# A change to a kernel

A Trainium2 kernel in Tile. Each change is traced through the code before it is run; then its result is given, and at the end why.

## The inputs

From the reference program:

~~~python
D_MODEL = 1024
BATCH = 1
SEQ = 128
DEPTH = 2
DEC_BATCH = 1
DEC_SEQ = 1024
PAST_LEN = 128
GRID_W = 64
N_MIXERS = 2
N_A = (DEPTH + 1) // 2
N_B = DEPTH // 2
HG_HEADS = 8
HG_DK = D_MODEL // HG_HEADS
HG_DV = D_MODEL // HG_HEADS
SCAN_CHUNK = 64
MIX_CHUNK = 128
ROWS_PER_CHUNK = MIX_CHUNK // GRID_W
CM_GROUPS = 8
CM_GROUP_W = D_MODEL // CM_GROUPS
D_FF = 4 * D_MODEL
N_MOD = 6
EPS = 1e-6
kernel_name = "hybrid_hgrn2_chunkmlp_diffusion_step"
_first_inputs = setup_inputs
_narrow_inputs = setup_inputs
~~~

The reference program's inputs, by name, type and shape:

~~~text
x_prompt: float32 [1, 128, 1024]
x_sample: float32 [1, 1024, 1024]
state_hgrn: float32 [1, 1, 2, 8, 128, 128]
c: float32 [1, 1024]
c_ctx: float32 [1024]
ada_w: float32 [2, 1024, 6144]
ada_b: float32 [2, 6144]
norm_mix_g: float32 [2, 1024]
norm_mlp_g: float32 [2, 1024]
mlp_w1: float32 [2, 1024, 4096]
mlp_w2: float32 [2, 4096, 1024]
hgrn_w_in: float32 [1, 1024, 5120]
hgrn_lb_logits: float32 [2, 2, 1024]
hgrn_onorm_g: float32 [1, 8, 128]
hgrn_w_out: float32 [1, 1024, 1024]
cm_w_in: float32 [1, 1024, 2048]
cm_ln_g: float32 [1, 1024]
cm_ln_b: float32 [1, 1024]
cm_w_s: float32 [1, 8, 128, 128]
cm_b_s: float32 [1, 8, 128]
cm_w_out: float32 [1, 1024, 1024]
final_norm_g: float32 [1024]
~~~

## The kernel

This version passes the check below. Parts that the changes do not touch are left out, as marked.

~~~python
from contextlib import ExitStack
import concourse.bass as bass
import concourse.tile as tile
from concourse import mybir
from concourse._compat import with_exitstack
F32 = mybir.dt.float32
F32R = mybir.dt.float32r
U8 = mybir.dt.uint8
AF = mybir.ActivationFunctionType
ALU = mybir.AluOpType
PSUM = bass.MemoryType.PSUM
EPS = 1e-6
T = 1152
NC = 9
TB = 384
NTB = 3
KD = 8
# ... lines 18 to 24 left out
V_COND = 96
V_ADA_B = 112
V_COLS = 208
# ... lines 28 to 55 left out
):
    nc = tc.nc
    const = ctx.enter_context(tc.tile_pool(name="const", bufs=1))
    big = ctx.enter_context(tc.tile_pool(name="big", bufs=1))
    wpool = ctx.enter_context(tc.tile_pool(name="wpool", bufs=2))
    scr = ctx.enter_context(tc.tile_pool(name="scr", bufs=4))
    psum = ctx.enter_context(tc.tile_pool(name="psum", bufs=4, space=PSUM))
    vec_sb = const.tile([128, V_COLS], F32, name="vec_sb")
    nc.sync.dma_start(out=vec_sb, in_=vecs)
    id_sb = const.tile([128, 128], F32, name="id_sb")
    sel_sb = const.tile([128, 6], F32, name="sel_sb")
    pick = const.tile([128, 4], F32R, name="pick")
    mask_sb = const.tile([128, 5, 32], U8, name="mask_sb")
# ... lines 69 to 76 stand in the diff
    oml = const.tile([128, 16], F32, name="oml")
    lbm = const.tile([128, 16], F32, name="lbm")
# ... lines 79 to 88 stand in the diff
            t = big.tile([128, T], F32, tag="X", name=f"x{k}", bufs=KD)
            xtiles[k] = t
    def ptile(name):
        return big.tile([128, TB], F32R, tag="P", name=name, bufs=48)
    def stile(name, n=TB):
        return scr.tile([128, n], F32, tag="s", name=name)
    def zps(name):
        return psum.tile([128, TB], F32, tag="z", name=name)
    def gps(name):
        return psum.tile([128, TB], F32, tag="g", name=name, bufs=3)
    def ranges(j):
# ... lines 100 to 178 stand in the diff
            ah, al = act(k)
            nc.tensor.matmul(ps, wh(k), ah, start=(k == 0), stop=False)
            nc.tensor.matmul(ps, wh(k), al, start=False, stop=False)
            nc.tensor.matmul(ps, wl(k), ah, start=False, stop=(k == n - 1))
    def mm_k(ps, w, act):
        mm3(ps, lambda k: w[0][:, k, :], lambda k: w[1][:, k, :], act, KD)
    def mm_p(ps, w, n2, act):
        mm3(ps, lambda k: w[0][:, n2, k, :], lambda k: w[1][:, n2, k, :], act, 4)
    def split(dst_h, dst_l, src, eng):
        nc.scalar.activation(dst_h, src, AF.Copy)
        eng.tensor_tensor(out=dst_l, in0=src, in1=dst_h.bitcast(F32), op=ALU.subtract)
    def ada_vec(l, s0, per, load, bc_tile, part, junk_tile):
        n = 48 - s0
        todo = [(qt, g) for qt in range(4) for g in range(n // per)]
        ahead = [load(*t) for t in todo[:2 // per or 1]]
        bc = None
        for i, (qt, g) in enumerate(todo):
# ... lines 196 to 223 left out
            raw = wpool.tile([128, 4, 256], F32, tag="raw", name="adav", bufs=2)
# ... lines 225 to 229 left out
    def ada_vec1(pool):
        part = pool.tile([128, 48, 2], F32, name="part")
        def load(qt, s):
            raw = pool.tile([128, 1, 256], F32, tag="ada", name="adav", bufs=2)
            nc.sync.dma_start(out=raw, in_=ada_w1[qt, s])
            return raw
        def bc_tile():
            return pool.tile([128, 512], F32, tag="bc", name="bc", bufs=1)
        def junk_tile():
            return psum.tile([128, 256], F32, tag="g", name="junk", bufs=3)
        return ada_vec(1, 0, 1, load, bc_tile, part, junk_tile)
    def make_a(i, k0=0, k1=KD):
        l, sub = divmod(i, 2)
        sc = mod[:, l, 24 * sub + 8 + k0:24 * sub + 8 + k1, :]
        g0 = (V_NORM_MIX if sub == 0 else V_NORM_MLP) + 8 * l
        g = vec_sb[:, g0 + k0:g0 + k1].unsqueeze(2).to_broadcast([128, k1 - k0, 2])
        nc.vector.scalar_tensor_tensor(out=amod[:, i, k0:k1], in0=sc, scalar=1.0, in1=g, op0=ALU.add, op1=ALU.mult)
    accs = {}
    sq_pool = [scr, "s", 4]
# ... lines 249 to 255 stand in the diff
            p, tag, n = sq_pool
            sq = p.tile([128, TB], F32, tag=tag, name="sq", bufs=n)
            nc.scalar.activation(sq, xs, AF.Square)
            (eng or nc.gpsimd).tensor_tensor(out=accs[j], in0=accs[j], in1=sq, op=ALU.add)
    rstds = {}
    rq = {}
    n4 = TB // 4
    def rms_a(j):
        ss = psum.tile([128, n4], F32, tag="n", name="ss", bufs=1)
        acc = accs.pop(j)
        for b in range(4):
            nc.tensor.matmul(ss[32 * b:32 * b + 32], ones_d, acc[:, b * n4:(b + 1) * n4], start=True, stop=True)
        q = scr.tile([128, n4], F32, tag="rq", name="rq", bufs=1)
# ... lines 269 to 281 stand in the diff
    def norm_a(i, j, k):
        l, sub = divmod(i, 2)
        r = rstds[j]
        if k == KD - 1:
            rstds.pop(j)
        t = stile("nt")
        hh = ptile("hh")
        for a, b, c in ranges(j):
            sl = slice(j * TB + a, j * TB + b)
# ... lines 291 to 296 left out
    def norm_b(i, j, k, t, hh):
        l, sub = divmod(i, 2)
        hl = ptile("hl")
# ... lines 300 to 304 left out
    def norm_gen(i, j, fin=True, k0=0, k1=KD):
        if fin:
            if j not in rq:
                rms_a(j)
                yield
                yield
                yield
            rms_b(j)
            yield
        last = None
        for k in range(k0, k1):
            cur = norm_a(i, j, k)
            if last:
                norm_b(i, j, k - 1, *last)
                yield
            last = cur
        norm_b(i, j, k1 - 1, *last)
        yield
    def drain(g):
        for _ in g:
            pass
    def step(g):
        next(g, None)
    def hact(j):
        return lambda k: H[k, j]
    def resid(l, m, n, j, ps):
        for a, b, c in ranges(j):
            xs = xtiles[n][:, j * TB + a:j * TB + b]
            g = mod[:, l, 8 * m + n, c:c + 1]
            nc.vector.scalar_tensor_tensor(out=xs, in0=ps[:, a:b], scalar=g, in1=xs, op0=ALU.mult, op1=ALU.add)
    def qstep(queue):
        while queue:
            try:
                next(queue[0])
                return True
            except StopIteration:
                queue.pop(0)
        return False
    def qdrain(queue):
        while qstep(queue):
# ... lines 345 to 383 stand in the diff
        nc.vector.tensor_tensor(out=lbm, in0=l0, in1=l1, op=ALU.max)
        nc.vector.tensor_tensor(out=lb, in0=l0, in1=lbm, op=ALU.subtract)
        nc.vector.tensor_tensor(out=oml, in0=l1, in1=lbm, op=ALU.subtract)
        nc.scalar.activation(lb, lb, AF.Exp)
        nc.scalar.activation(oml, oml, AF.Exp)
        nc.vector.tensor_tensor(out=oml, in0=oml, in1=lb, op=ALU.add)
# ... lines 390 to 392 left out
        alloc_x()
        nc.sync.dma_start(out=sel_sb, in_=sel)
        nc.vector.tensor_copy(pick, sel_sb[:, 2:6])
        for k in range(KD):
            nc.sync.dma_start(out=xtiles[k][:, tbs(0)], in_=xT[k, :, tbs(0)])
# ... lines 398 to 403 stand in the diff
                    nc.sync.dma_start(out=raw, in_=ada_w[q, kp])
                    araw[q, kp] = raw
            def a_mm(q):
                ps = psum.tile([128, 512], F32, tag="g", name="adaps", bufs=3)
                for kk in range(KD):
# ... lines 409 to 441 left out
                    zp0[sect, j] = zps("zps")
# ... lines 443 to 498 left out
        with tc.tile_pool(name="gla", bufs=1, reuse_waits="tile") as gla:
# ... lines 500 to 511 left out
            def z_groups(h):
                st = {}
                def silu(dst):
                    def f(j, ps):
                        s = stile("sig")
                        nc.scalar.activation(s, ps, AF.Sigmoid)
                        nc.vector.tensor_tensor(out=dst[:, tbs(j)], in0=ps, in1=s, op=ALU.mult)
                    return f
                def vtok(vt):
                    def f(j, ps):
                        s = stile("vT")
                        nc.scalar.activation(s, ps, AF.Copy)
                        return lambda: vtr(vt, j, s)
# ... lines 525 to 531 left out
                    def f(j, ps):
                        Fs = F[:, d, tbs(j)]
                        nc.scalar.activation(Fs, ps, AF.Sigmoid)
                        nc.gpsimd.tensor_scalar(out=Fs, in0=Fs, scalar1=oml[:, 8 * d + h:8 * d + h + 1],
                                                scalar2=lb[:, 8 * d + h:8 * d + h + 1], op0=ALU.mult, op1=ALU.add)
                    return f
                evs = {}
                def begin(sect):
# ... lines 540 to 544 left out
                        og = big.tile([128, T], F32, tag="X", name=f"og{h}", bufs=KD)
# ... lines 546 to 554 left out
                    else:
                        if sect == 1:
                            st["F"] = gla.tile([128, 2, T], F32, tag="F", name="F")
# ... lines 558 to 565 left out
                for sect, j in seq:
                    if sect not in evs:
                        begin(sect)
                    w, ev = evs[sect]
                    if h == 0 and (sect, j) in zp0:
                        ps = zp0[sect, j]
# ... lines 572 to 577 stand in the diff
                    if (sect == 0 and j == 2 or sect == 4) if h == 0 else j == 0:
                        w_ahead()
                    yield st
                if post:
                    post()
            order = [(0, 0), (1, 2), (0, 1), (1, 1), (0, 2), (1, 0)]
            def gla_gen(h, st):
                q, F, vt, og = st["q"], st["F"], st["v"], st["og"]
                K = gla.tile([128, 2, T], F32, tag="K", name="K")
                Q = gla.tile([128, 2, T], F32, tag="Q", name="Q")
# ... lines 588 to 591 left out
                for j in range(NTB):
                    eng = nc.vector if h == 7 else nc.gpsimd
# ... lines 594 to 752 left out
            for h in range(8):
# ... lines 754 to 768 left out
                drain(prev)
                prev, cur = cur, gla_gen(h, st)
                step(cur)
            drain(ada)
            make_a(1)
            for h in range(1, 4):
                split_og(h, 2)
                nc.sync.dma_start(out=xtiles[h], in_=xT[h])
            for np_ in range(4):
                w = w_next()
# ... lines 779 to 784 stand in the diff
                        if j < 2 or n2 == 0 and np_ > 0 or np_ == 2:
                            step(cur)
                        if np_ == 1 and n2 == 0:
                            for h in range(4, 7):
                                split_og(h, j)
                            if j == 2:
                                for k in range(4, 7):
                                    nc.sync.dma_start(out=xtiles[k], in_=xT[k])
            drain(prev)
            drain(cur)
            for j in range(NTB):
                split_og(7, j)
# ... lines 797 to 806 stand in the diff
            def f(j):
# ... lines 808 to 873 stand in the diff
                qstep(pend)
            s_load(gm, 0)
            for half in range(2):
                ws = [w_next()]
                for c in range(NC):
                    j, o = divmod(c, 3)
                    ps = psum.tile([128, 512], F32, tag="z", name="vps")
                    for k in range(KD):
                        if len(ws) <= k // 2:
                            ws.append(w_next())
                        wh, wl = ws[k // 2]
                        ah = H[k, j][0][:, o * 128:(o + 1) * 128]
                        al = H[k, j][1][:, o * 128:(o + 1) * 128]
# ... lines 887 to 894 stand in the diff
                            qstep(pend)
                        if c == 2:
                            while len(pend) > 1:
                                qstep(pend)
                        if c == 5:
                            qdrain(pend)
# ... lines 901 to 924 left out
        def gmlp2(gm, v):
            US = {}
            c3 = "p (c t) -> p c t"
            def spatial(g, j, u, wsg, bias):
# ... lines 929 to 937 left out
                us = v[:, 3 * j:3 * j + 3, g * 128:(g + 1) * 128]
                nc.vector.tensor_tensor(out=us, in0=s.rearrange(c3, t=128), in1=u.rearrange(c3, t=128), op=ALU.mult)
            def us_split(g, j):
                uh = ptile("uh")
                ul = ptile("ul")
                src = v[:, 3 * j:3 * j + 3, g * 128:(g + 1) * 128]
                nc.scalar.activation(uh.rearrange(c3, t=128), src, AF.Copy)
                eng = nc.gpsimd if g % 4 == 3 else nc.vector
# ... lines 946 to 948 left out
            for g in range(8):
                w = w_next()
                wsg, bias = sw.pop(g)
                bsg = bias
                if g + 1 < 8:
                    s_load(gm, g + 1)
# ... lines 955 to 960 stand in the diff
                        w_ahead()
                        rps = psum.tile([128, 128], F32, tag="g", name="rowsum", bufs=3)
                        nc.tensor.matmul(rps, ones_h, wsg, start=True, stop=True)
                        nc.vector.scalar_tensor_tensor(out=bias, in0=rps, scalar=lnb[:, g:g + 1],
                                                       in1=bsg, op0=ALU.mult, op1=ALU.add)
# ... lines 966 to 969 left out
            def o_body(n, w, j):
                ps = zps("cops")
                mm_k(ps, w, lambda k: US[k, j])
                resid(1, 2, n, j, ps)
            for n in range(4):
# ... lines 975 to 980 stand in the diff
                        sq_step(0, n)
            ws = {}
            def t_body(i):
                def f(j):
# ... lines 985 to 995 stand in the diff
            v = gmlp(gm, pend)
            pend = gmlp2(gm, v)
        def final_gen(j):
            if j not in rq:
                rms_a(j)
                yield
                yield
                yield
            rms_b(j)
# ... lines 1005 to 1018 stand in the diff
        return np.ascontiguousarray(a)
    def cols(a):
        return a.reshape(-1, 128).T
    out = {}
    x = np.concatenate([i["x_prompt"][0], i["x_sample"][0]], axis=0)
# ... lines 1024 to 1057 left out
def kernel(**inputs):
# ... lines 1059 to 1063 left out
    args = [nc.dram_tensor(n, a.shape, mybir.dt.from_np(a.dtype), kind="ExternalInput").ap() for n, a in arrays.items()]
    for n, shape in _OUTS:
        args.append(nc.dram_tensor(n, shape, F32, kind="ExternalOutput").ap())
# ... lines 1067 to 1071 left out
~~~

## The check

Each version is built for the chip and then run in the instruction-level simulator with its race detector on. The run must end, and the outputs must be finite and agree with the reference within bounds. A version can fail by a data race, a semaphore race, a deadlock, NaN or inf, wrong values, a read of memory that it has not written, or a refusal by the build. The simulator fills memory that was never written with NaN and refuses most reads of bytes that still belong to an earlier tile. Tile gives a tile its slot at its first write; tiles of one tag take their slots in the order in which the code first writes them, while other ready work may be reordered; a deadlock over slots is found when the kernel is built. The race detector takes semaphore waits and drains, with what follows from them, as order. Queue order serves between TensorE's matmuls and transposes, except in the row-tile case below; on another engine it does not order a compute instruction's write after an earlier compute instruction's read, whatever the distance. It also counts as data races, when nothing orders them, two engines on one PSUM bank and 32-partition quadrant, reads included; two matmuls from different row tiles of one tiling mode into one bank and quadrant; and two Pool instructions in which different Q7 cores both read or both write the same 16 partitions, the cores being counted from each operand's start partition. A wait on an engine's compute instruction covers its earlier compute instructions. Most reads of SBUF or PSUM bytes last written under another tensor's name are refused, padding included.

## Change 1, to the kernel above

~~~diff
--- before.py
+++ after.py
@@ -69,8 +69,6 @@
     ones_d = const.tile([128, 32], F32, name="ones_d")
     ones_h = const.tile([128, 128], F32, name="ones_h")
     eps_sb = const.tile([128, 1], F32, name="eps_sb")
-    sc32 = const.tile([128, KD, 32], F32, name="sc32")
-    sgc = const.tile([128, KD, 2], F32, name="sgc")
     mod = const.tile([128, 2, 48, 2], F32, name="mod")
     amod = const.tile([128, 4, KD, 2], F32, name="amod")
     lb = const.tile([128, 16], F32, name="lb")
@@ -79,10 +77,6 @@
     nc.vector.memset(ones_d, 1.0 / 1024.0)
     nc.vector.memset(ones_h, 1.0 / 128.0)
     nc.vector.memset(eps_sb, EPS)
-    nc.vector.memset(sc32, 0.0)
-    conds = vec_sb[:, V_COND:V_COND + 16].rearrange("p (k c) -> p k c", c=2)
-    nc.scalar.activation(sgc, conds, AF.Sigmoid)
-    nc.vector.tensor_tensor(out=sc32[:, :, 0:2], in0=conds, in1=sgc, op=ALU.mult)
     xtiles = {}
     def alloc_x():
         for k in range(KD):
@@ -100,79 +94,170 @@
         return [(0, 128, 0), (128, TB, 1)] if j == 0 else [(0, TB, 1)]
     def tbs(j):
         return slice(j * TB, (j + 1) * TB)
-    specs = []
+    wsrc = []
+    items = []
+    uses = []
+    def add_load(src, shape):
+        wsrc.append([src, shape, None, None])
+        return len(wsrc) - 1
+    def add_item(kind, lids, arg, eng):
+        for i in lids:
+            if wsrc[i][2] is None:
+                wsrc[i][2] = len(items)
+            wsrc[i][3] = len(items)
+        items.append((kind, lids, arg, eng))
+    def plain(src, shape, eng):
+        uses.append(len(items))
+        add_item("plain", (add_load(src, shape),), None, eng)
     for h in range(8):
         for sect in (3, 0, 1, 2, 4) if h == 0 else (4, 3, 0, 1, 2):
-            specs.append((w_in[sect * 8 + h], [KD, 128], nc.gpsimd))
+            plain(w_in[sect * 8 + h], [KD, 128], nc.gpsimd)
     for part in range(2):
         for p in range(4):
-            specs.append((w_out[part, p], [2, 4, 128], nc.gpsimd))
+            plain(w_out[part, p], [2, 4, 128], nc.gpsimd)
+    W_SPLIT = ("A11", "A12", "S1", "S2", "S4", "S3", "A22")
     def mlp_specs(l):
-        for b in range(8):
-            for n in range(4):
-                specs.append((w1[l, 4 * b + n], [KD, 128], nc.gpsimd if b == 0 else nc.vector))
-            for p in range(4):
-                specs.append((w2[l, b, p], [2, 4, 128], nc.gpsimd if b == 7 else nc.vector))
+        for part in range(2):
+            engs = (SUM_ENG[part], LO_ENG[part])
+            for b in range(8):
+                pairs = [[add_load(w1[l, 4 * b + 2 * p + i], [KD, 128]) for i in range(2)] for p in range(2)]
+                tail = part == 1 and b == 7
+                down = [add_load(w2[l, b, p], [2, 4, 128]) for p in range(4)]
+                at = {}
+                def comb(p, names):
+                    for name in names:
+                        at[p, name] = len(items)
+                        add_item("comb", pairs[p], name, engs)
+                def unit(p):
+                    for n2 in range(1 if tail else 2):
+                        at["u", 2 * p + n2] = len(items)
+                        add_item("plain" if tail else "unit", (down[p],), n2, nc.gpsimd if tail else LO2_ENG[part])
+                comb(0, W_SPLIT[:6])
+                comb(1, W_SPLIT[:3])
+                comb(0, W_SPLIT[6:])
+                comb(1, W_SPLIT[3:6])
+                if tail:
+                    comb(1, W_SPLIT[6:])
+                for p in range(4):
+                    unit(p)
+                    if p == 0 and not tail:
+                        comb(1, W_SPLIT[6:])
+                uses.extend(at[p, n] for p, n in UP if not (tail and p == "u"))
+                if tail:
+                    uses.extend(at["u", 2 * p] for p in range(4))
+                else:
+                    uses.extend(at["u", n] for n in range(2, 8))
+    UP = [(0, n) for n in ("A11", "S1", "A12", "S2", "S4", "S3")] + [(1, "A11"), (1, "S1"), (0, "A22")]
+    UP += [(1, n) for n in ("A12", "S2", "S4", "S3")] + [("u", 0), ("u", 1), (1, "A22")]
+    SUM_ENG = (nc.gpsimd, nc.vector)
+    LO_ENG = (nc.vector, nc.vector)
+    LO2_ENG = (nc.vector, nc.vector)
     mlp_specs(0)
     for half in range(2):
         for kp in range(4):
-            specs.append((cw_v[half, kp], [2, 512], nc.gpsimd if half == 0 else nc.vector))
+            plain(cw_v[half, kp], [2, 512], nc.gpsimd if half == 0 else nc.vector)
     for g in range(8):
-        specs.append((cw_u[g], [KD, 128], nc.vector))
+        plain(cw_u[g], [KD, 128], nc.vector)
     for n in range(8):
-        specs.append((cw_out[n], [KD, 128], nc.vector if n < 4 else nc.gpsimd))
+        plain(cw_out[n], [KD, 128], nc.vector if n < 4 else nc.gpsimd)
     mlp_specs(1)
     wextra = []
-    wrot = [0]
     raws = {}
     whl = {}
-    wstate = {"load": 0, "split": 0, "use": 0}
+    sums = []
+    wst = {"load": 0, "split": 0, "use": 0}
+    slots = {"raw": 2, "wh": 2, "wl": 2, "whx": 0, "wlx": 0}
+    class Operand(list):
+        tags = ()
+    def wtile(tag, shape, dt, name):
+        pool = wextra[0] if tag[-1] == "x" else wpool
+        slots[tag] -= 1
+        return pool.tile([128] + shape, dt, tag=tag, name=name, bufs=2)
     def w_load():
-        i = wstate["load"]
-        if i >= len(specs):
-            return
-        src, shape, _ = specs[i]
-        raw = wpool.tile([128] + shape, F32, tag="raw", name="wraw", bufs=2)
+        i = wst["load"]
+        if i >= len(wsrc):
+            return False
+        src, shape, first, _ = wsrc[i]
+        tags = ["raw"]
+        if all(items[k][0] != "plain" for k in range(min(wst["split"], first), first + 1)):
+            tags.append("wh")
+        tags = [t for t in tags if slots[t]]
+        if not tags:
+            return False
+        raw = wtile(tags[0], shape, F32, "wraw")
         nc.sync.dma_start(out=raw, in_=src)
-        raws[i] = raw
-        wstate["load"] += 1
+        raws[i] = (raw, tags[0])
+        wst["load"] += 1
+        return True
+    def hi_lo(w, src, eng):
+        nc.scalar.activation(w[0], src, AF.Copy)
+        eng.tensor_tensor(out=w[1], in0=src, in1=w[0].bitcast(F32), op=ALU.subtract)
+    def w_unit():
+        tag = max(("wl", "wlx", "whx"), key=lambda t: slots[t])
+        t = wtile(tag, [2, 4, 128], F32R, "wunit")
+        w = Operand([t[:, 0], t[:, 1]])
+        w.tags = (tag,)
+        return w
     def w_split(dst=None):
-        i = wstate["split"]
-        if i >= len(specs):
-            return
-        if wstate["load"] <= i:
-            w_load()
-        _, shape, eng = specs[i]
-        if dst:
-            pool = None
-        elif wextra:
-            wrot[0] = (wrot[0] + 1) % 4
-            pool, sfx = (wextra[0], "x") if wrot[0] < 2 else (wpool, "")
+        i = wst["split"]
+        if i >= len(items):
+            return False
+        kind, lids, arg, eng = items[i]
+        while wst["load"] <= max(lids):
+            if not w_load():
+                return False
+        if kind == "plain":
+            shape = wsrc[lids[0]][1]
+            tags = max((("whx", "wlx"), ("wh", "wl")), key=lambda p: min(slots[t] for t in p))
+            if dst:
+                w = Operand(dst)
+            elif min(slots[t] for t in tags):
+                w = Operand([wtile(t, shape, F32R, nm) for t, nm in zip(tags, ("whi", "wlo"))])
+                w.tags = tags
+            else:
+                return False
+            hi_lo(w, raws[lids[0]][0], eng)
+            whl[i] = w
+        elif slots["wl"] + slots["wlx"] + slots["whx"] < 1:
+            return False
+        elif kind == "unit":
+            whl[i] = w_unit()
+            hi_lo(whl[i], raws[lids[0]][0][:, arg], eng)
         else:
-            pool, sfx = wpool, ""
-        raw = raws.pop(i)
-        if dst:
-            hi, lo = dst
-        else:
-            hi = pool.tile([128] + shape, F32R, tag="wh" + sfx, name="whi")
-            lo = pool.tile([128] + shape, F32R, tag="wl" + sfx, name="wlo")
-        nc.scalar.activation(hi, raw, AF.Copy)
-        eng.tensor_tensor(out=lo, in0=raw, in1=hi.bitcast(F32), op=ALU.subtract)
-        whl[i] = (hi, lo)
-        wstate["split"] += 1
-        while wstate["load"] < min(len(specs), wstate["split"] + (2 if wextra else 1)):
-            w_load()
+            (a11, a12), (a21, a22) = [[raws[r][0][:, 4 * k:4 * k + 4, :] for k in range(2)] for r in lids]
+            add, sub = eng
+            w = whl[i] = w_unit()
+            if arg == "A11":
+                s1 = psum.tile([128, 4, 128], F32, tag="g", name="s1", bufs=3)
+                sums.append(s1)
+                nc.vector.tensor_tensor(out=s1, in0=a21, in1=a22, op=ALU.add)
+                add.tensor_tensor(out=a21, in0=a11, in1=a21, op=ALU.subtract)
+            hi_lo(w, sums.pop() if arg == "S1" else
+                  {"A11": a11, "A12": a12, "S2": a11, "S4": a12, "S3": a21, "A22": a22}[arg], sub)
+            if arg == "A12":
+                add.tensor_tensor(out=a11, in0=a22, in1=a21, op=ALU.subtract)
+                add.tensor_tensor(out=a12, in0=a12, in1=a11, op=ALU.subtract)
+        wst["split"] += 1
+        for li in lids:
+            if wsrc[li][3] < wst["split"]:
+                slots[raws.pop(li)[1]] += 1
+        ahead = (2 if kind == "plain" else 4) if wextra else 1
+        while wst["load"] < min(len(wsrc), max(lids) + 1 + ahead) and w_load():
+            pass
+        return True
     def w_next():
-        i = wstate["use"]
-        wstate["use"] += 1
-        while wstate["split"] <= i:
-            w_split()
+        i = uses[wst["use"]]
+        wst["use"] += 1
+        while i not in whl:
+            assert w_split()
         return whl.pop(i)
-    def w_ahead(depth=None):
+    def w_done(w):
+        for t in w.tags:
+            slots[t] += 1
+    def w_ahead(depth=None, most=2):
         d = depth if depth is not None else (3 if wextra else 1)
         n = 0
-        while wstate["split"] < wstate["use"] + d and n < 2:
-            w_split()
+        while wst["split"] < wst["use"] + d and n < most and w_split():
             n += 1
     def mm3(ps, wh, wl, act, n, k0=0, k1=None):
         for k in range(k0, n if k1 is None else k1):
@@ -249,7 +334,7 @@
     def sq_step(j, k, eng=None):
         xs = xtiles[k][:, tbs(j)]
         if j not in accs:
-            acc = scr.tile([128, TB], F32, tag="acc", name="acc", bufs=1)
+            acc = (wextra[0] if wextra and j == 1 else scr).tile([128, TB], F32, tag="acc", name="acc", bufs=1)
             nc.scalar.activation(acc, xs, AF.Square)
             accs[j] = acc
         else:
@@ -269,13 +354,13 @@
         nc.scalar.activation(q, ss, AF.Sqrt, bias=eps_sb[:, 0:1])
         nc.vector.reciprocal(q, q)
         rq[j] = q
-    def rms_b(j, pool=None):
+    def rms_b(j, pool=None, tag="rstd"):
         rp = psum.tile([128, TB], F32, tag="n", name="rp", bufs=1)
         q = rq.pop(j)
         for b in range(4):
             nc.tensor.matmul(rp[:, b * n4:(b + 1) * n4], sel_sb[:, 2 + b:3 + b].to_broadcast([128, 128]), q,
                              start=True, stop=True)
-        r = (pool or scr).tile([128, TB], F32, tag="rstd", name="rstd", bufs=1)
+        r = (pool or scr).tile([128, TB], F32, tag=tag, name="rstd", bufs=1)
         nc.scalar.activation(r, rp, AF.Copy)
         rstds[j] = r
     H = {}
@@ -345,39 +430,125 @@
             pass
     def idle():
         return iter(())
-    def first_groups(body, pend):
-        ws = [w_next()]
-        for j in range(NTB):
-            for i in range(3):
-                if j == 0 and i > 0:
-                    ws.append(w_next())
-                if i == 0 and j < 2:
-                    while len(pend) > 2 - j:
-                        qstep(pend)
-                body(i, ws[i], j)
-                if j == 2 and i > 0:
-                    w_split()
-                for _ in range(3):
-                    qstep(pend)
-                if j == 1 and i == 2:
-                    qdrain(pend)
-    def tail_groups(bodies, make_norm, per_step, lag, per_w):
-        queue = []
-        for j in range(NTB):
+    def tail_groups(bodies, make_norm, per_step, lag, per_w, js=range(NTB), queue=()):
+        queue = list(queue)
+        for i, j in enumerate(js):
             for n, body in enumerate(bodies):
-                if j and n == lag:
-                    rms_a(j - 1)
-                if j and n == lag + (per_w == 2):
-                    queue.append(make_norm(j - 1))
+                if i and n == lag:
+                    rms_a(js[i - 1])
+                if i and n == lag + (per_w == 2):
+                    queue.append(make_norm(js[i - 1]))
                 body(j)
                 for _ in range(per_step):
                     qstep(queue)
-                if j == 0 and n < per_w:
+                if i == 0 and n < per_w or j == js[-1]:
                     w_ahead()
-                if j == NTB - 1 and n >= per_w and n % per_w == 0:
-                    w_split()
-        queue.append(make_norm(NTB - 1))
+        queue.append(make_norm(js[-1]))
         return queue
+    HC = {}
+    ADA_PACE = (0.3, 0.7)
+    env = {}
+    half = TB // 2
+    def norm_t(i, j, k, t):
+        l, sub = divmod(i, 2)
+        for a, b, c in ranges(j):
+            sl = slice(j * TB + a, j * TB + b)
+            nc.vector.scalar_tensor_tensor(out=t[:, a:b], in0=xtiles[k][:, sl], scalar=amod[:, i, k, c:c + 1],
+                                           in1=rstds[j][:, a:b], op0=ALU.mult, op1=ALU.mult)
+            nc.scalar.activation(t[:, a:b], t[:, a:b], AF.Identity, bias=mod[:, l, 24 * sub + k, c:c + 1])
+    H_ALL = ("B11", "T1", "B22", "T2", "T3", "B21", "T4")
+    def comb0(i):
+        if 0 not in rq:
+            rms_a(0)
+            yield
+            yield
+            yield
+        rms_b(0)
+        yield
+        sub = ALU.subtract
+        for q in range(4):
+            h = {}
+            for r in range(2):
+                t = stile("nt")
+                norm_t(i, 0, q + 4 * r, t)
+                h["B%d1" % (r + 1)], h["B%d2" % (r + 1)] = t[:, 0:half], t[:, half:TB]
+                yield
+            for r in range(2):
+                t = gps("ht")
+                h["T%d" % (2 * r + 1)], h["T%d" % (2 * r + 2)] = t[:, 0:half], t[:, half:TB]
+            for t, a, b in (("T1", "B12", "B11"), ("T2", "B22", "T1"), ("T4", "B21", "T2"), ("T3", "B22", "B12")):
+                nc.vector.tensor_tensor(out=h[t], in0=h[a], in1=h[b], op=sub)
+            yield
+            for x, n in enumerate(H_ALL):
+                t = big.tile([128, 2, half], F32R, tag="P", name="hc", bufs=48)
+                HC[0, n, q] = (t[:, 0], t[:, 1])
+                hi_lo(HC[0, n, q], h[n], nc.vector)
+                if x in (3, 6):
+                    yield
+        rstds.pop(0)
+    def comb1(i, qs, last):
+        def put(n, q, t):
+            w = []
+            for x in range(2):
+                if env["px"]:
+                    env["px"] -= 1
+                    w.append(env["yp"].tile([128, TB], F32R, tag="PX", name="hc", bufs=8))
+                else:
+                    w.append(ptile("hc"))
+            HC[1, n, q] = w
+            hi_lo(w, t, nc.vector)
+        def normed(j, k):
+            t = env["nt"].tile([128, TB], F32, tag="sq", name="nt", bufs=3)
+            norm_t(i, j, k, t)
+            return t
+        def minus(n, a, b, out=None):
+            t = out or gps("ht")
+            nc.vector.tensor_tensor(out=t, in0=a, in1=b, op=ALU.subtract)
+            return t
+        for q in qs:
+            b11 = normed(1, q)
+            yield
+            b12 = normed(2, q)
+            yield
+            put("B11", q, b11)
+            t1 = minus("T1", b12, b11)
+            yield
+            put("T1", q, t1)
+            yield
+            b22 = normed(2, q + 4)
+            yield
+            t2 = minus("T2", b22, t1)
+            put("T2", q, t2)
+            yield
+            put("B22", q, b22)
+            yield
+            minus("T3", b22, b12, b12)
+            put("T3", q, b12)
+            yield
+            b21 = normed(1, q + 4)
+            yield
+            put("B21", q, b21)
+            yield
+            put("T4", q, minus("T4", b21, t2))
+            yield
+        if last:
+            rstds.pop(1)
+            rstds.pop(2)
+    def mlp_norm(i):
+        def rest(j):
+            if j == 2:
+                if 2 not in rq:
+                    rms_a(2)
+                    yield
+                    yield
+                    yield
+                rms_b(2, None, "acc")
+                yield
+                yield from comb1(i, (0, 1), False)
+            else:
+                rms_b(1)
+                yield
+        return lambda j: rest(j) if j else comb0(i)
     with tc.manual_schedule():
         l0 = vec_sb[:, V_LOGIT:V_LOGIT + 16]
         l1 = vec_sb[:, V_LOGIT + 16:V_LOGIT + 32]
@@ -398,6 +569,12 @@
         zp0 = {}
         with tc.tile_pool(name="start", bufs=14, reuse_waits="tile") as sp:
             araw = {}
+            sc32 = sp.tile([128, KD, 32], F32, name="sc32", bufs=1)
+            sgc = sp.tile([128, KD, 2], F32, name="sgc", bufs=1)
+            conds = vec_sb[:, V_COND:V_COND + 16].rearrange("p (k c) -> p k c", c=2)
+            nc.vector.memset(sc32, 0.0)
+            nc.scalar.activation(sgc, conds, AF.Sigmoid)
+            nc.vector.tensor_tensor(out=sc32[:, :, 0:2], in0=conds, in1=sgc, op=ALU.mult)
             def a_load(q):
                 for kp in range(4):
                     raw = sp.tile([128, 2, 512], F32, tag="ada", name="adar")
@@ -572,6 +749,8 @@
                     else:
                         ps = zps("zps")
                         mm_k(ps, w, hact(j))
+                    if j == 2:
+                        w_done(w)
                     if post:
                         post()
                     post = ev(j, ps)
@@ -779,6 +958,8 @@
                 for n2 in range(2 if np_ < 3 else 1):
                     for j in range(NTB):
                         out_group(0, w, np_, n2, j)
+                        if n2 == 1 and j == 2:
+                            w_done(w)
                         if j == 0 and n2 == 0:
                             w_ahead()
                         step(prev)
@@ -797,10 +978,12 @@
             nc.sync.dma_start(out=xtiles[7], in_=xT[7])
         rest = ctx.enter_context(tc.tile_pool(name="rest", bufs=2, reuse_waits="tile"))
         wextra.append(rest)
-        wrot[0] = 3
+        slots["whx"] = slots["wlx"] = 2
         sq_pool[:] = [rest, "sq", 3]
         for j in range(NTB):
             out_group(0, w, 3, 1, j)
+            if j == 2:
+                w_done(w)
             w_ahead()
         ws = {}
         def wo_body(np_, n2):
@@ -808,66 +991,197 @@
                 if np_ not in ws:
                     ws[np_] = w_next()
                 out_group(1, ws[np_], np_, n2, j)
+                if n2 == 1 and j == 2:
+                    w_done(ws[np_])
                 sq_step(j, 2 * np_ + n2)
             return f
-        pend = tail_groups([wo_body(p, n2) for p in range(4) for n2 in range(2)], lambda j: norm_gen(1, j), 1, 3, 2)
-        def mlp(l, pend, make_norm, yp, ada):
+        pend = tail_groups([wo_body(p, n2) for p in range(4) for n2 in range(2)], mlp_norm(1), 2, 3, 2)
+        W_H = {"A11": ("B11", "Y"), "S1": ("T1", "Z"), "A12": ("B21", "X"), "S2": ("T2", "Y"), "S4": ("B22", "Z"),
+               "S3": ("T3", "Y"), "A22": ("T4", "Y")}
+        def mlp(l, pend, make_norm, yp, ada, early):
+            env["yp"] = yp
+            env["nt"] = rest
+            env["px"] = 8
             hid = {}
-            def a_body(n, w, j):
-                ps = zps("aps1")
-                mm_k(ps, w, hact(j))
-                rl = stile("rl")
-                nc.scalar.activation(rl, ps, AF.Relu)
-                sq = stile("sqh")
-                nc.scalar.activation(sq, rl, AF.Square)
-                hh = yp.tile([128, TB], F32R, tag="Y", name="hidh")
-                hl = yp.tile([128, TB], F32R, tag="Y", name="hidl")
-                split(hh, hl, sq, nc.vector)
-                hid[n % 4, j] = (hh, hl)
-            def b_body(w, np_, n2, j):
-                ps = zps("bps")
-                mm_p(ps, w, n2, lambda k: hid[k, j])
-                resid(l, 5, 2 * np_ + n2, j, ps)
+            late = []
+            def flush():
+                for f in late:
+                    f()
+                late.clear()
+            def squared(n, j, t, relu):
+                hid[n, j] = [yp.tile([128, TB], F32R, tag="Y", name=nm, bufs=16) for nm in ("hidh", "hidl")]
+                hh, hl = hid[n, j]
+                if relu:
+                    nc.scalar.activation(t, t, AF.Relu)
+                nc.scalar.activation(t, t, AF.Square)
+                nc.scalar.activation(hh, t, AF.Copy)
+                late.append(lambda: nc.vector.tensor_tensor(out=hl, in0=t, in1=hh.bitcast(F32), op=ALU.subtract))
+            quads = {}
+            def product(part, q, name, w, tick):
+                st = quads.setdefault(q, {})
+                b, bank = W_H[name]
+                n1, n2 = 2 * q, 2 * q + 1
+                first = bank not in st
+                if first:
+                    st[bank] = zps("quad")
+                p = st[bank][:, 0:half] if part == 0 else st[bank]
+                go = {} if first else {"skip_group_check": True}
+                for k in range(4):
+                    bh, bl = HC[part, b, k]
+                    nc.tensor.matmul(p, w[0][:, k, :], bh, start=(first and k == 0), stop=False, **go)
+                    nc.tensor.matmul(p, w[0][:, k, :], bl, start=False, stop=False, **go)
+                    nc.tensor.matmul(p, w[1][:, k, :], bh, start=False, stop=(k == 3), **go)
+                w_done(w)
+                def temp(n, t):
+                    if part == 1:
+                        pool, tag, bufs = (scr, "s", 4) if name in ("A11", "S1") else (rest, "sq", 3)
+                        return pool.tile([128, TB], F32, tag=tag, name="qt", bufs=bufs)
+                    if ("t", n) not in st:
+                        st["t", n] = stile("qt")
+                    return st["t", n][:, half * t:half * (t + 1)]
+                at = {"A11": (n1, 0), "A12": (n1, 0), "S1": (n2, 1), "S3": (n2, 1), "S2": (n1, 1), "S4": (n1, 1),
+                      "A22": (n2, 0)}[name]
+                if name in ("A11", "S1", "S2"):
+                    st[at] = temp(*at)
+                    nc.scalar.activation(st[at], p, AF.Copy)
+                    flush()
+                elif name == "A22":
+                    t = temp(*at)
+                    nc.scalar.activation(t, p, AF.Relu)
+                    flush()
+                    if part == 0:
+                        squared(n2, 0, st["t", n2], False)
+                    else:
+                        squared(n2, 1, t, False)
+                    quads.pop(q)
+                else:
+                    t = st[at]
+                    nc.vector.tensor_tensor(out=t, in0=p, in1=t, op=ALU.add)
+                    flush()
+                    if part == 1:
+                        squared(at[0], at[1] + 1, t, True)
+                    elif name == "S4":
+                        squared(n1, 0, st["t", n1], True)
+                    elif name == "S3":
+                        nc.scalar.activation(t, t, AF.Relu)
+                tick(0)
+            def b_mm(ps, w, j, k0=0, k1=4):
+                mm3(ps, lambda k: w[0][:, k, :], lambda k: w[1][:, k, :], lambda k: hid[k, j], 4, k0, k1)
+            def part_js(part):
+                return (0,) if part == 0 else (2, 1)
+            def block(part, tick, tail):
+                ws, pss = [], {}
+                def begin(n, j):
+                    pss[n, j] = zps("bps")
+                    b_mm(pss[n, j], ws[n], j, 0, 2)
+                    tick(1)
+                def end(n, j):
+                    b_mm(pss[n, j], ws[n], j, 2, 4)
+                    resid(l, 5, n, j, pss.pop((n, j)))
+                    tick(1)
+                j0 = part_js(part)[0]
+                for q, name in UP:
+                    if q != "u":
+                        product(part, q, name, w_next(), tick)
+                    elif not tail:
+                        ws.append(w_next())
+                        begin(name, j0)
+                if tail:
+                    return
+                if part == 0:
+                    for n in (2, 3):
+                        ws.append(w_next())
+                        begin(n, 0)
+                    flush()
+                    for n in range(4):
+                        end(n, 0)
+                else:
+                    flush()
+                    for n in range(2):
+                        end(n, 2)
+                    for n in range(2):
+                        begin(n, 1)
+                        end(n, 1)
+                for w in ws:
+                    w_done(w)
+                for n in range(len(ws), 8):
+                    w = w_next()
+                    for j in part_js(part):
+                        ps = zps("bps")
+                        b_mm(ps, w, j)
+                        resid(l, 5, n, j, ps)
+                        tick(1)
+                    w_done(w)
+            pace = [0.0]
             step(ada)
-            for blk in range(8):
-                if blk == 0:
-                    first_groups(a_body, pend)
-                    todo = [3]
-                else:
-                    todo = range(4 * blk, 4 * blk + 4)
-                for n in todo:
-                    w = w_next()
-                    for j in range(NTB):
-                        a_body(n, w, j)
-                        if j == 0:
-                            w_ahead()
-                        step(ada)
-                if blk < 7:
-                    for np_ in range(4):
-                        w = w_next()
-                        for n2 in range(2):
-                            for j in range(NTB):
-                                b_body(w, np_, n2, j)
-                                if j == 0 and n2 == 0:
-                                    w_ahead()
-                                step(ada)
-                else:
-                    ws = {}
-                    def t_body(np_, n2):
-                        def f(j):
-                            if np_ not in ws:
-                                ws[np_] = w_next()
-                            b_body(ws[np_], np_, n2, j)
-                            sq_step(j, 2 * np_ + n2)
-                        return f
-                    drain(ada)
-                    if l == 0:
-                        make_a(2)
-                        make_a(3)
-                    return tail_groups([t_body(p, n2) for p in range(4) for n2 in range(2)], make_norm, 1, 3, 2)
-        with tc.tile_pool(name="y0", bufs=24, reuse_waits="tile") as yp:
+            while (0, "T4", 3) not in HC:
+                qstep(pend)
+            for part in range(2):
+                for blk in range(8):
+                    last = blk == 7
+                    count = [0]
+                    def tick(kind):
+                        count[0] += 1
+                        w_ahead(6, 2)
+                        pace[0] += ADA_PACE[part]
+                        if pace[0] >= 1:
+                            pace[0] -= 1
+                            step(ada)
+                        if part == 0 and last and count[0] == 9:
+                            pend.append(comb1(2 * l + 1, (2, 3), True))
+                        if part == 0 or blk > 0:
+                            qstep(pend)
+                    block(part, tick, part == 1 and last)
+                    if not (part and last):
+                        hid.clear()
+                    if last:
+                        for key in [x for x in HC if x[0] == part]:
+                            HC.pop(key)
+                    if part == 0 and last:
+                        qdrain(pend)
+                        pend.extend(early())
+            drain(ada)
+            qdrain(pend)
+            if l == 0:
+                make_a(2)
+                make_a(3)
+            ws = {}
+            begun = {}
+            def t_body(np_, n2):
+                def f(j):
+                    if np_ not in ws:
+                        ws[np_] = w_next()
+                    w = ws[np_]
+                    us = [[x[:, i] for x in w] for i in range(2)]
+                    n = 2 * np_ + n2
+                    if np_ == 0 and n2 == 0:
+                        for i in range(2):
+                            begun[i] = zps("bps")
+                            b_mm(begun[i], us[i], j, 0, 2)
+                        flush()
+                    ps = begun.pop(n, None)
+                    if ps is not None:
+                        b_mm(ps, us[n2], j, 2, 4)
+                    else:
+                        ps = zps("bps")
+                        b_mm(ps, us[n2], j)
+                    if n2 == 1 and j == 2:
+                        w_done(w)
+                    resid(l, 5, n, j, ps)
+                    sq_step(j, n)
+                return f
+            return tail_groups([t_body(p, n2) for p in range(4) for n2 in range(2)], make_norm, 1, 3, 2,
+                               (1, 2), [make_norm(0)] if l == 0 else [])
+        def early_sq():
+            for k in range(KD):
+                sq_step(0, k)
+                yield
+                yield
+            rms_a(0)
+            yield
+        with tc.tile_pool(name="y0", bufs=1, reuse_waits="tile") as yp:
             with tc.tile_pool(name="adap", bufs=1, reuse_waits="tile") as ap:
-                pend = mlp(0, pend, lambda j: norm_gen(2, j), yp, ada_vec1(ap))
+                pend = mlp(0, pend, lambda j: norm_gen(2, j), yp, ada_vec1(ap), lambda: [early_sq()])
         def gmlp(gm, pend):
             v = gm.tile([128, NC, 1024], F32, name="v")
             while len(pend) > 2:
@@ -887,8 +1201,10 @@
                         nc.tensor.matmul(ps, ah, wh[:, k % 2, :], start=(k == 0), stop=False)
                         nc.tensor.matmul(ps, ah, wl[:, k % 2, :], start=False, stop=False)
                         nc.tensor.matmul(ps, al, wh[:, k % 2, :], start=False, stop=(k == KD - 1))
-                        if c == NC - 1 and k % 2 == 1 and k < KD - 1:
-                            w_split()
+                        if c == NC - 1 and k % 2 == 1:
+                            w_done(ws[k // 2])
+                            if k < KD - 1:
+                                w_split()
                     nc.scalar.activation(v[:, c, half * 512:(half + 1) * 512], ps, AF.Gelu_apprx_tanh)
                     if half == 0 and c < 6:
                         for _ in range(4):
@@ -955,6 +1271,8 @@
                 for j in range(NTB):
                     ps = zps("ups")
                     mm_k(ps, w, hact(j))
+                    if j == 2:
+                        w_done(w)
                     u = stile("u")
                     nc.scalar.activation(u, ps, AF.Gelu_apprx_tanh)
                     if j == 0:
@@ -975,6 +1293,8 @@
                 w = w_next()
                 for j in range(NTB):
                     o_body(n, w, j)
+                    if j == 2:
+                        w_done(w)
                     if j == 0:
                         w_ahead()
                     if j == 1:
@@ -985,11 +1305,13 @@
                     if i not in ws:
                         ws[i] = w_next()
                     o_body(4 + i, ws[i], j)
+                    if j == 2:
+                        w_done(ws[i])
                     if j > 0:
                         sq_step(j, i)
                     sq_step(j, 4 + i)
                 return f
-            return tail_groups([t_body(i) for i in range(4)], lambda j: norm_gen(3, j), 2, 1, 1)
+            return tail_groups([t_body(i) for i in range(4)], mlp_norm(3), 4, 1, 1)
         lnb = const.tile([128, KD], F32, name="lnb")
         nc.vector.tensor_scalar(out=lnb, in0=vec_sb[:, V_LN_B:V_LN_B + 8], scalar1=128.0, scalar2=None, op0=ALU.mult)
         with tc.tile_pool(name="gm", bufs=1, reuse_waits="tile") as gm:
@@ -1005,14 +1327,14 @@
             yield
             r = rstds.pop(j)
             for k in range(KD):
-                y = stile("y")
+                y = env["yp"].tile([128, TB], F32, tag="y", name="y", bufs=3)
                 nc.vector.scalar_tensor_tensor(out=y, in0=xtiles[k][:, tbs(j)],
                                                scalar=vec_sb[:, V_FINAL + k:V_FINAL + k + 1], in1=r,
                                                op0=ALU.mult, op1=ALU.mult)
                 nc.sync.dma_start(out=yT[k, :, tbs(j)], in_=y)
                 yield
-        with tc.tile_pool(name="y1", bufs=24, reuse_waits="tile") as yp:
-            qdrain(mlp(1, pend, final_gen, yp, idle()))
+        with tc.tile_pool(name="y1", bufs=1, reuse_waits="tile") as yp:
+            qdrain(mlp(1, pend, final_gen, yp, idle(), lambda: [early_sq(), final_gen(0)]))
 def _layout(i):
     import numpy as np
     def f(a):
~~~

### Trace

1. Hunks in order.
 - `sc32`, `sgc` leave `const`, and their four setup lines go to the `start` pool.
 - The weight queue becomes `wsrc`/`items`/`uses` with counted `slots` on tags raw, wh, wl, whx, wlx.
 - `sq_step` puts `acc` for j=1 in `rest`; `rms_b` takes a tag.
 - `first_groups` goes; `comb0`, `comb1`, `mlp_norm` come (tags P, PX, sq, s and PSUM g).
 - `w_done` calls appear in the projection loops.
 - `mlp` is rewritten into two column parts with seven products per pair (PSUM z, tag Y).
 - `final_gen` takes `y` from `env["yp"]`; the Y pools get explicit bufs.

2. Algebra. Are the seven products right? At "A11": s1=A21+A22, then a21=A11-A21 (S3). At "A12", after its copy, a11=A22-a21=A21+A22-A11 (S2) and a12=A12-S2 (S4). Activations: T1=B12-B11, T2=B22-T1, T3=B22-B12, T4=B21-T2. Bank Y gathers A11·B11, S2·T2, S3·T3, A22·T4; Z gathers S1·T1 and S4·B22; X holds A12·B21. The outputs are C11=X+first Y, C12=Z+Y after S2, C22=Y after S3 + Z's first product, and C21=the last Y. With T4 negated, that is Winograd's scheme. Overwrites: a11 is split as A11 before A12's step alters it, and a12 likewise. The algebra closes.

3. PSUM flags. `first` gives `start` only on k=0 of a bank's first product, and later products run without it. By the Trainium skill's PSUM page, a matmul without `first_mm` adds where the bit is set. In part 0 only columns 0:192 are used, by all products of the bank alike. Reads of Y between products go to ACT or DVE; Tile orders pairs of engines on one bank. The page allows a synchronised read of a partial sum.

4. z banks (4). Quad 0 takes Y0, Z0, X0; then Y1. Z1 comes while Y0 still awaits (0,"A22"). X0 was last read at A12 and Z0 at S4, both earlier, so free slots exist from the pool. u0 and u1 with Y1 make three; after (1,"A22"), four `bps` banks are held in part 0. Four suffice.

5. g banks (3). Holders: s1 from "A11" to "S1"; two `ht` in `comb0`; t1/t2 in `comb1`. In `comb0`: 2+1=3. In `comb1`: t1, t2 and s1 at the T2 line, then t2, t4 and s1 at T4: 3. `junk` comes in ada steps, between yields, where `comb1` holds one: 3. Does `comb0` overlap ada's first step? `comb0` has 21 yields; the first tail gives 8 qsteps at j=1 and 16 at j=2, so it ends before `mlp` begins. The gmlp tail gives 12+16. Closed. GpSimd gets only SBUF tiles; s1 and its split go to DVE and ACT, so no Pool operand lies in PSUM. Each DVE subtraction has at most one PSUM input.

6. P tiles (48). `comb0` writes 7 per q, 28 in all. First tail: at j=1 it has written 7, against 32 free (24 read before the tail, 8 by j=0's outputs); all 28 come in j=2, with 40 free. gmlp tail: 14 against 16, then 28 against 32. `comb1(0,1)` writes 28 tiles: 8 PX plus 20 P, and 48-28=20 exactly. `comb1(2,3)` is appended at tick 9 of block 7, when quad 1's A11 and S1 have used up B11 and T1 for good (8 tiles). Ticks 11, 12, 14 and 15 put two each: 8, while A12 to S3 free more; T3's put is at tick 16, after the last product's matmuls. No wait points forward.

7. One-buffer tags. scr `acc`: j=0, then j=2 after `rms_a(0)`, then rstd of j=2 after `rms_a(2)`; `early_sq` comes after `qdrain`, past both pops. `rstd`: j=1's follows `comb0`'s last read. `rq`: j=1's is consumed before `rms_a(2)`, and early j=0's before the tail's `rms_a(1)`: at l=0 `norm_gen(2, 0)` heads the queue, and at l=1 `final_gen(0)` is drained.

8. Temporaries. Part 0 scr "s": n2 of quad 0 plus two of quad 1, three of four. Part 1: S2 and A22 use `sq` (3), while A11 and S1 use "s". `flush` runs at the next product, before u0 reads `hid[0]` and `hid[1]`. In the tail `begun` takes k=0,1, then `flush`, then k=2,3, so `hid[3,1]`'s low half is written first. Y: 4·2·2=16, its bufs.

9. Weight slots. Can `assert w_split()` fire? The two pairs take the two raw and the two wh buffers between them; pair 0's are released at its A22, before `unit(0)` loads. Operands have six slots (wl, wlx, whx); part 0 holds four units in `ws`, leaving two. Plain items come after all comb items of the tail, whose down loads take only raw; four wh/wl pairs cover the four held `ws`. In the tails a full pool makes `w_ahead` return False, not assert. For GLA, `begin` and the section order are left out; `w_done` at j==2 is taken as printed.

10. Order in x. Part 0 changes only j=0 columns; `comb1` reads j=1,2 and is drained before part 1 writes them. `early_sq` reads j=0 after all eight part 0 blocks.

11. Space at y1, bytes: P 73728, X 36864, wpool 24576, scr 9600, rest 22528 (acc included), y1 24576+12288+4608=41472; sum 208768. Printed const tiles are near 3436: about 212,200 against about 208 KiB (the SBUF page). At y0 adap's 4480 replaces y's 4608. It fits narrowly; unseen tiles could matter, but the old y0 total was about 576 below this.

12. Names. `half` in the body is 192 after the plain loop; gmlp's `half` is local. `UP` and the engine tuples precede `mlp_specs(0)`. sc32 is written in `start` before its matmuls.

13. Weighing. No printed line leads to a fault. The riskiest new access is `comb1(2,3)` writing P tiles while the last block still reads part 0's; it closes on the `count[0] == 9` placement and the counts of step 6. Remaining doubt lies in the narrow space and the hidden GLA order. The forecast is a pass.

Verdict before the run: it passes the check (chance of passing: 70 in 100).

### Result

The version passed the check.

## Why change 1 passed

A near version deadlocked:

~~~text
DeadlockException: Deadlock detected!
Tile acc_9363 (needed by I-9364, InstActivation from kernel.py::344) is waiting for a slot of tag 'acc' (without tag= or offset=, a tile's tag is its name) of pool 'scr' (bufs=1); all of that tag's slots are held by acc_9166.
If the tiles on a line above must be live at the same time, raise bufs= for their tag or give some of them another tag.
  line 1389, in kernel: with tile.TileContext(nc) as tc:
~~~

From that version to this one:

~~~diff
--- before.py
+++ after.py
@@ -70,6 +70,4 @@
     ones_h = const.tile([128, 128], F32, name="ones_h")
     eps_sb = const.tile([128, 1], F32, name="eps_sb")
-    sc32 = const.tile([128, KD, 32], F32, name="sc32")
-    sgc = const.tile([128, KD, 2], F32, name="sgc")
     mod = const.tile([128, 2, 48, 2], F32, name="mod")
     amod = const.tile([128, 4, KD, 2], F32, name="amod")
@@ -80,8 +78,4 @@
     nc.vector.memset(ones_h, 1.0 / 128.0)
     nc.vector.memset(eps_sb, EPS)
-    nc.vector.memset(sc32, 0.0)
-    conds = vec_sb[:, V_COND:V_COND + 16].rearrange("p (k c) -> p k c", c=2)
-    nc.scalar.activation(sgc, conds, AF.Sigmoid)
-    nc.vector.tensor_tensor(out=sc32[:, :, 0:2], in0=conds, in1=sgc, op=ALU.mult)
     xtiles = {}
     def alloc_x():
@@ -235,5 +229,5 @@
             w = whl[i] = w_unit()
             if arg == "A11":
-                s1 = psum.tile([128, 4, 128], F32, tag="n", name="s1", bufs=1)
+                s1 = psum.tile([128, 4, 128], F32, tag="g", name="s1", bufs=3)
                 sums.append(s1)
                 nc.vector.tensor_tensor(out=s1, in0=a21, in1=a22, op=ALU.add)
@@ -341,5 +335,5 @@
         xs = xtiles[k][:, tbs(j)]
         if j not in accs:
-            acc = scr.tile([128, TB], F32, tag="acc", name="acc", bufs=1)
+            acc = (wextra[0] if wextra and j == 1 else scr).tile([128, TB], F32, tag="acc", name="acc", bufs=1)
             nc.scalar.activation(acc, xs, AF.Square)
             accs[j] = acc
@@ -576,4 +570,10 @@
         with tc.tile_pool(name="start", bufs=14, reuse_waits="tile") as sp:
             araw = {}
+            sc32 = sp.tile([128, KD, 32], F32, name="sc32", bufs=1)
+            sgc = sp.tile([128, KD, 2], F32, name="sgc", bufs=1)
+            conds = vec_sb[:, V_COND:V_COND + 16].rearrange("p (k c) -> p k c", c=2)
+            nc.vector.memset(sc32, 0.0)
+            nc.scalar.activation(sgc, conds, AF.Sigmoid)
+            nc.vector.tensor_tensor(out=sc32[:, :, 0:2], in0=conds, in1=sgc, op=ALU.mult)
             def a_load(q):
                 for kp in range(4):
~~~

The change holds at the handover of the squared-sum tile in `tail_groups`. `body(j)` for n=0 calls `sq_step(j, …)`, whose `nc.scalar.activation(acc, xs, AF.Square)` is written before `rms_a(js[i - 1])`, the last reader of the previous column's `acc`. With one `scr` slot for both, ACT would stop there until TensorE reached `rms_a`. Here `acc = (wextra[0] if wextra and j == 1 else scr).tile(…)` spares ACT that stop: j=1 uses `rest`, and j=2 waits only for `rms_a(0)`, written during j=1 or, in the tail of `mlp`, before it.

The near version kept all in `scr`, and the message shows one `acc` waiting for another. It also put `s1` in PSUM tag "n" with `bufs=1`, which `ss` in `rms_a` needs. The likely pair is j=1 and j=2. In the last column `w_ahead()` writes A11's `s1` before `rms_a(1)`; `s1` is freed only after S1's ACT copy, queued behind the blocked Square. `ss` then waits for `s1`, and the cycle closes. Here `s1` is in "g".

The old kernel had one `acc` slot too, but nothing written between the Square and `rms_a` took tag "n". The rule, one slot freed by its last reader, comes from the message and the code. Either edit alone: not run.

On a chip. No chip run of this version is shown, and a pass in the simulator leaves that open.

The trace in hindsight. The forecast was right. Step 7 touched the tile that the message names: "scr `acc`: j=0, then j=2 after `rms_a(0)`" is true, and is what the `rest` line buys. It did not ask what `s1` in tag "n" would have done, nor set the j=2 Square against the later `rms_a(1)`. One detail of step 9 is wrong: with a full pool it is `w_split` that returns False, which ends the loop in `w_ahead`; `w_ahead` itself returns nothing. Recounted and holding: 21 yields in `comb0`, 8+16 and 12+16 qsteps, 28 tiles as 8+20, ticks 11, 12, 14 and 15, 3436 bytes of printed const before padding, and 576 over the old y0. Step 6's freed tiles, step 9's section order and step 11's total leaned partly on left-out lines; the pass settles the space and the slots for the build.

To carry over. When, under `tc.manual_schedule()`, a one-buffer tile is rewritten before the code reaches its previous holder's last reader, check what the work between them takes: a PSUM slot that the reader needs and that only the stalled engine can free closes a cycle.
